# A change to a kernel

A Trainium2 kernel in raw Bass. Each change is traced through the code before it is run; then its result is given, and at the end why.

## The inputs

From the reference program:

~~~python
D_MODEL = 1024
BATCH = 1
SEQ = 1024
DEPTH = 1
DEC_BATCH = 8
DEC_SEQ = 4
PAST_LEN = 8192
PAGE_SIZE = 128
GROUP_DIM = 64
W_A = 6 * GROUP_DIM
W_B = 4 * GROUP_DIM
W_C = 6 * GROUP_DIM
D_MIX = W_A + W_B + W_C
D_IN = 2 * W_A + W_B + 3 * W_C
CONV_A_WIDTH = 31
CONV_A_HIST = CONV_A_WIDTH - 1
POOL_WINDOWS = (2, 4, 8, 16)
POOL_GROUP = W_B // len(POOL_WINDOWS)
POOL_HIST = max(POOL_WINDOWS) - 1
CONV_C_WIDTH = 3
CONV_C_HIST = CONV_C_WIDTH - 1
N_EXPERT_GROUPS = 4
EXPERTS_PER_GROUP = 4
N_EXPERTS = N_EXPERT_GROUPS * EXPERTS_PER_GROUP
TOP_K = 2
D_EXPERT = 512
LN_EPS = 1e-5
DEEPNORM_ALPHA = (2 * DEPTH) ** 0.25
DEEPNORM_BETA = (8 * DEPTH) ** -0.25
kernel_name = 'hybrid_conv_pool_shortconv_hiermoe_step'
_drawn_inputs = setup_inputs
def setup_inputs(seed: int = 0) -> dict:
    key = jax.random.key(seed)
    ks = jax.random.split(key, 32)
    f = jnp.float32
    nrm = lambda k, shape, s: jax.random.normal(k, shape, f) * s
    L = DEPTH
    return {
        'x_prompt': nrm(ks[0], (BATCH, SEQ, D_MODEL), 1.0),
        'x_sample': nrm(ks[1], (DEC_BATCH, DEC_SEQ, D_MODEL), 1.0),
        'state_conv_a': nrm(ks[2], (L, DEC_BATCH, CONV_A_HIST, W_A), 0.5),
        'state_pool_b': nrm(ks[3], (L, DEC_BATCH, POOL_HIST, W_B), 1.0),
        'state_conv_c': nrm(ks[4], (L, DEC_BATCH, CONV_C_HIST, W_C), 0.5),
        'w_in': nrm(ks[5], (L, D_MODEL, D_IN), D_MODEL ** -0.5),
        'b_in': nrm(ks[6], (L, D_IN), 0.02),
        'conv_a_w': nrm(ks[7], (L, CONV_A_WIDTH, W_A), CONV_A_WIDTH ** -0.5),
        'conv_a_b': nrm(ks[8], (L, W_A), 0.02),
        'ln_a_g': 1.0 + nrm(ks[9], (L, W_A), 0.02),
        'ln_a_b': nrm(ks[10], (L, W_A), 0.02),
        'w_pool': nrm(ks[11], (L, len(POOL_WINDOWS), POOL_GROUP, POOL_GROUP), POOL_GROUP ** -0.5),
        'pool_scale': 1.0 + nrm(ks[12], (L, W_B), 0.1),
        'conv_c_w': nrm(ks[13], (L, CONV_C_WIDTH, W_C), CONV_C_WIDTH ** -0.5),
        'w_out': nrm(ks[14], (L, D_MIX, D_MODEL), DEEPNORM_BETA * D_MIX ** -0.5),
        'b_out': nrm(ks[15], (L, D_MODEL), 0.02),
        'ln1_g': 1.0 + nrm(ks[16], (L, D_MODEL), 0.02),
        'ln1_b': nrm(ks[17], (L, D_MODEL), 0.02),
        'w_router_group': nrm(ks[18], (L, D_MODEL, N_EXPERT_GROUPS), D_MODEL ** -0.5),
        'b_router_group': nrm(ks[19], (L, N_EXPERT_GROUPS), 0.01),
        'w_router_expert': nrm(ks[20], (L, D_MODEL, N_EXPERTS), D_MODEL ** -0.5),
        'b_router_expert': nrm(ks[21], (L, N_EXPERTS), 0.01),
        'w_gate': nrm(ks[22], (L, N_EXPERTS, D_MODEL, D_EXPERT), D_MODEL ** -0.5),
        'w_up': nrm(ks[23], (L, N_EXPERTS, D_MODEL, D_EXPERT), D_MODEL ** -0.5),
        'w_down': nrm(ks[24], (L, N_EXPERTS, D_EXPERT, D_MODEL), DEEPNORM_BETA * D_EXPERT ** -0.5),
        'ln2_g': 1.0 + nrm(ks[25], (L, D_MODEL), 0.02),
        'ln2_b': nrm(ks[26], (L, D_MODEL), 0.02),
    }
def setup_inputs(seed=0):
    import zlib
    import numpy as np
    out = dict(_drawn_inputs(seed))
    spreads = {}
    factors = {'conv_a_b': 4.577,
     'ln_a_g': 20.035,
     'ln_a_b': 41.254,
     'b_out': 11.719,
     'b_router_group': 22.072,
     'b_router_expert': 20.41,
     'ln2_g': 21.992,
     'ln2_b': 21.958,
     'pool_scale': 3.786,
     'state_conv_c': 2.714}
    for name, (base, spread) in spreads.items():
        noise = np.random.default_rng([zlib.crc32(name.encode()), seed]).standard_normal(out[name].shape)
        drawn = base * np.exp(spread * noise) if base else spread * noise
        out[name] = __import__('jax').numpy.asarray(drawn.astype(out[name].dtype))
    for name, factor in factors.items():
        out[name] = (out[name] * factor).astype(out[name].dtype)
    return out
~~~

## The kernel

This version passes the check below. Parts that the changes do not touch are left out, as marked.

~~~python
from contextlib import ExitStack
import concourse.bass as bass
from concourse import mybir
F32 = mybir.dt.float32
F32R = mybir.dt.float32r
BF16 = mybir.dt.bfloat16
I32 = mybir.dt.int32
U32 = mybir.dt.uint32
ALU = mybir.AluOpType
ACT = mybir.ActivationFunctionType
AX = mybir.AxisListType.X
ds = bass.ds
P = 128
D = 1024
SEQ, DECB, DECT = 1024, 8, 4
NS = DECB * DECT
TOK = SEQ + NS
KD = D // P
NT = (TOK + P - 1) // P
# ... lines 20 to 28 left out
NG, EPG = 4, 4
NE = NG * EPG
F = 512
# ... lines 32 to 34 left out
MAXT = (2 * TOK + NE * (P - 1)) // P
# ... lines 36 to 55 left out
def build(nc, x_prompt, x_sample, st_a, st_b, st_c, w_in, b_in, conv_a_w, conv_a_b, ln_a_g, ln_a_b,
# ... lines 57 to 62 left out
    yp, ys = y_p[0], y_s.rearrange("b t d -> (b t) d")
    with ExitStack() as ctx:
# ... lines 65 to 67 left out
        def S(name):
            if name not in sems:
                sems[name] = ctx.enter_context(nc.semaphore(name))
            return sems[name]
# ... lines 72 to 79 left out
        NTI = sb("NTI", [P, 2 * NE], I32)
# ... lines 81 to 90 left out
        wrt = const(KD * (NG + NE))
        brt = const(NG + NE)
# ... lines 93 to 146 left out
        OHB = mx(2 * NT * NE).rearrange("p (k i e) -> p k i e", k=2, i=NT)
        OH1, OH2 = (OHB[:, k].rearrange("p i (g j) -> p i g j", g=NG) for k in range(2))
        prod = mx(NT * NE).rearrange("p (i g j) -> p i g j", i=NT, g=NG)
        Mb = mx(NT * NE // 2).bitcast(BF16).rearrange("p (i e) -> p i e", i=NT)
        ntf, inc, exc, ci, ci2 = (mx(NE) for _ in range(5))
# ... lines 152 to 167 left out
        scat, scat_s = (mx(1).bitcast(U32) for _ in range(2))
# ... lines 169 to 171 left out
        xg, yrow, hid = F2[:, 0:D], F2[:, TOK:TOK + D], F2[:, 2 * TOK:2 * TOK + F]
# ... lines 173 to 182 left out
        prods = [(mix[:, 5 + c], F2[:, TOK:2 * TOK], mix[:, 6 + c] if c < CC - 1 else gs) for c in range(CC)]
        PER_A, PER_B = P // LAS, P // LBS
        squares = F2[:, 3 * TOK:4 * TOK].rearrange("p (c t) -> p c t", c=CA)
        sample_prod = mix[:, 7, 0:DECT * DECB * TAPS].rearrange("p (t b j) -> p t b j", t=DECT, b=DECB)
        vec_rows = MIX[:, 0:2 * P].rearrange("p (s n) -> p s n", s=2)
        hist_a = MIX[:, 2 * P:2 * P + 2 * WA].rearrange("p (s n) -> p s n", s=2)
        hist_b = MIX[:, 2 * P + 2 * WA:2 * P + 2 * WA + WB]
        hist_c = MIX[:, 2 * P + 2 * WA + WB:2 * P + 3 * WA + WB]
        jobs = ([(f"m{g}", "centred", 3 * (g + 1)) for g in range(3)]
                + [("a0", "state_out_a", 1), ("a1", "state_out_a", 2), ("v0", "stdev_a", 1),
                   ("a2", "state_out_a", 3), ("a3", "state_out_a", 4), ("v1", "stdev_a", 2),
                   ("c0", "state_out_bc", 1), ("c1", "state_out_bc", 2), ("v2", "stdev_a", 3),
                   ("p00", "pool_out", 1), ("p10", "pool_out", 2), ("b01", "state_out_bc", 4), ("b2", "state_out_bc", 5)]
                + [(f"p{c}{g}", "pool_out", CB * g + c + 1) for g in range(1, 3) for c in range(CB)])
        job_no = {name: j for j, (name, _, _) in enumerate(jobs)}
        MB = {name: 6 + j % 2 for j, (name, _, _) in enumerate(jobs)}
        def misc_ready(eng, name):
            eng.wait_ge(S("misc_done"), job_no[name] + 1)
        def conv_steps(eng, c):
            eng.wait_ge(S("gate_mul"), 2 * (c + 1))
            w_all = pcA[:, c::CA].rearrange("p (o j) -> p o j", o=1).to_broadcast((P, DECB, TAPS))
            if c > 0:
                eng.wait_ge(S("sample_conv"), 2 * c)
            for t in range(DECT):
                eng.tensor_tensor(sample_prod[:, t], aS[:, c, :, t:t + TAPS], w_all, ALU.mult
                                  ).then_inc(S("sample_taps"), 1)
            sem, base = S("conv_taps"), 2 * TAPS * c
            accs = (bank(6), bank(7))
            outs = (mix[:, c, 0:512], mix[:, c, 512:SEQ])
            for j in range(TAPS):
                w = pcA[:, j * CA + c:j * CA + c + 1]
                ins_ = (aP[:, c, j:j + 512], aP[:, c, j + 512:j + SEQ])
                for h in range(2):
                    if j == 0:
                        if c > 0:
                            eng.wait_ge(sem, base - 1 + h)
                        ins = eng.tensor_scalar(accs[h], ins_[h], w, pcol(COL_CB + c), ALU.mult, ALU.add)
                    else:
                        eng.wait_ge(sem, base + 2 * (j - 1) + h + 1)
                        ins = eng.scalar_tensor_tensor(accs[h] if j < TAPS - 1 else outs[h], ins_[h], w, accs[h],
                                                       ALU.mult, ALU.add)
                    ins.then_inc(sem, 1)
                    if j == 1 and h == 1:
                        tail = mix[:, c, SEQ:]
                        eng.wait_ge(S("sample_taps"), DECT * (c + 1))
                        eng.tensor_reduce(tail.rearrange("p (b t) -> p t b", b=DECB), sample_prod, AX, ALU.add
                                          ).then_inc(S("sample_conv"), 1)
                    if j == 2 and h == 1:
                        eng.wait_ge(S("sample_conv"), 2 * c + 1)
# ... lines 232 to 239 stand in the diff
            return (xg if NORMS[k] == NT else x1c[NORMS[k]])[0:norm_rows(k)]
        def normed(k):
            b = 2 if k % 2 == 0 else 0
            return PS[0:norm_rows(k), b:b + 2, :].rearrange("p b n -> p (b n)")
        def x_bank(i):
            return 2 + 2 * (i % 3)
        def group_of(i):
            return (i * P + rows_of(i) - 1) // GRP
        N_U, N_C, N_BG = 2 * CA, 2 * CA + CB, 2 * CA + CB + 2 * CC
        def wait_lo(eng, e, u):
            eng.wait_ge(S("unit_lo"), 6 * e + u + 1)
        def lo_unit(eng, e, u):
            _h, l = unit_parts(u)
            eng.wait_ge(S("unit_hi"), 6 * e + u + 1)
            eng.tensor_tensor(by_row(u, l), raw_rows(u), by_row(u, unit_parts(u)[0].bitcast(F32)), ALU.subtract
                              ).then_inc(S("unit_lo"), 1)
        def unit_parts(u):
            if u < 4:
                return wo[:, 0, 2 * u:2 * u + 2, :], wo[:, 1, 2 * u:2 * u + 2, :]
            return wd[:, 0, 2 * (u - 4):2 * (u - 3), :], wd[:, 1, 2 * (u - 4):2 * (u - 3), :]
        def unit_raw(u):
            return unit[u].rearrange("p (k n) -> p k n", k=2)
        def raw_rows(u):
            if u < 4:
                return unit[u].rearrange("p (s k f) -> p k s f", s=2, k=2)
            return unit_raw(u)
        def by_row(u, part):
            return part.rearrange("p k (s f) -> p k s f", s=2) if u < 4 else part
        def first_last(eng, e):
            return [eng.value_load(NTI[0:1, ds(e + h * NE, 1)], min_val=0, max_val=MAXT - 1) for h in range(2)]
        def expert_tiles(eng, tile):
            eng.wait_ge(S("counts_ready"), 2)
            def one(e, splits):
                first, last = first_last(eng, e)
                with eng.If(first < last):
                    with eng.Fori(first, last) as t:
                        tile(t, e, False)
                tile(last, e, splits)
            with eng.Fori(0, NE - 1) as e:
                one(e, True)
            one(NE - 1, None)
        def load_unit(sp, e, u):
            if u < 4:
                for h, w in enumerate((w_gate, w_up)):
                    src = w[0, ds(e, 1)].rearrange("a (p k) f -> p (a k) f", p=P)[:, 2 * u:2 * u + 2, :]
                    sp.dma_start(unit[u][:, h * D:(h + 1) * D].rearrange("p (k f) -> p k f", k=2), src
                                 ).then_inc(S(f"unit_raw{u}"), 16)
            else:
                v = u - 4
# ... lines 289 to 301 left out
        def _(sp):
# ... lines 303 to 360 left out
            misc_ready(sp, "b2")
            load_wo(2)
            sp.wait_ge(S("tap_products"), CC)
            load_wo(3)
            sp.wait_ge(S("state_out_bc"), 5)
            for b in range(DECB):
                r = (b % PER_B) * LBS + DECT
                sp.dma_start(nb_s[0, b], out_b[r:r + HB, b // PER_B, :]).then_inc(S("state_stored_bc"), 16)
            sp.dma_start(nb_p[0, 0], out_b[0:HB, 2, :]).then_inc(S("state_stored_bc"), 16)
            sp.wait_ge(S("win_lo"), NCH)
            sp.wait_ge(S("state_stored_a"), 16 * DECB)
            sp.wait_ge(S("state_stored_bc"), 16 * (2 * DECB + 3))
            for dst, src in ((bc_bo, b_out), (bc_g1, ln1_g), (bc_b1, ln1_b)):
                sp.dma_start(dst, src[0:1, :].to_broadcast((P, D))).then_inc(S("ln1_rows"), 16)
            misc_ready(sp, "v2")
            sp.wait_ge(S("ln_a_norm"), 9)
            load_t(0)
            sp.wait_ge(S("short_conv"), 2 * CC)
            load_t(1)
            load_t(2)
            for i in range(NT):
                sp.wait_ge(S("x1_ready"), i + 1)
                M = rows_of(i)
                sp.dma_start(x1_dram[i * P:i * P + M, :], trow[(i + 2) % 3][0:M]).then_inc(S("x1_stored"), 16)
                sp.dma_start(acc_dram[i * P:i * P + M, :], trow[(i + 2) % 3][0:M]).then_inc(S("sum_stored"), 16)
                if i == 0:
                    sp.dma_start(x1_dram[TOK:TOK + P, :], trow[2]).then_inc(S("pad_stored"), 16)
                    sp.dma_start(acc_dram[TOK:TOK + P, :], trow[2]).then_inc(S("pad_stored"), 16)
                    sp.wait_ge(S("pad_stored"), 32)
                if i + 3 < NT:
                    sp.wait_ge(S("x1_stored"), 16 * (i + 1))
                    sp.wait_ge(S("sum_stored"), 16 * (i + 1))
                    sp.wait_ge(S("x1_turned"), i + 1)
                    load_t(i + 3)
                if i == 0:
                    for u in range(4):
                        sp.wait_ge(S("wo_lo"), u + 1)
                        load_unit(sp, 0, u)
            sp.wait_ge(S("mix_lo"), NT)
            for u in (4, 5):
                load_unit(sp, 0, u)
            def load_expert(e):
                for u in range(6):
                    wait_lo(sp, e - 1, u)
                    load_unit(sp, e, u)
            load_expert(1)
            with sp.Fori(2, NE) as e:
                load_expert(e)
            for u in range(6):
                wait_lo(sp, NE - 1, u)
# ... lines 411 to 424 stand in the diff
        def _(pool):
            own = Tally(S("pool_setup"))
            def then(ins):
                pool.wait_ge(own.sem, own(ins))
            own(pool.memset(ident, 0.0))
            own(pool.memset(ones, 1.0))
            own(pool.memset(TRI[:, :, :], 1.0))
            own(pool.memset(wpool, 0.0))
            own(pool.memset(epsc, EPS))
            for a, hist in ((aP, HA), (bP, HB), (cP, HC)):
                own(pool.memset(a[:, :, 0:hist], 0.0))
            own(pool.iota(tpos, [[1, HB + 1]], base=1, channel_multiplier=0, allow_small_or_imprecise_dtypes=True))
            pool.wait_ge(own.sem, own.n)
            pool.affine_select(out=ident, in_=ident, compare_op=ALU.not_equal, fill=1.0, base=0,
                               pattern=[[-1, P]], channel_multiplier=1).then_inc(S("ident_ready"), 1)
            pool.affine_select(out=TRI[:, 0, :], in_=TRI[:, 0, :], compare_op=ALU.is_gt, fill=0.0, base=0,
                               pattern=[[1, P]], channel_multiplier=-1).then_inc(S("ident_ready"), 1)
            def win_lo(n, q):
                pool.wait_ge(S("win_hi"), n + 1)
                pool.tensor_tensor(win[:, q, 1], wraw[q].rearrange("p (k m) -> p k m", k=KD),
                                   win[:, q, 0].bitcast(F32), ALU.subtract).then_inc(S("win_lo"), 1)
            def gate_mul(m, n, P_, S_, c, hist):
                pool.wait_ge(S("projected"), n)
                pool.wait_ge(S("history_in"), 4)
                p_, s_ = P_[:, ds(c, 1), hist:hist + SEQ], S_[:, ds(c, 1), :, hist:hist + DECT]
                pool.tensor_tensor(p_, p_, gs[:, 0:SEQ].rearrange("p (a t) -> p a t", a=1), ALU.mult
                                   ).then_inc(S("gate_mul"), 1)
                pool.tensor_tensor(s_, s_, gs[:, SEQ:].rearrange("p (a b t) -> p a b t", a=1, b=DECB), ALU.mult
                                   ).then_inc(S("gate_mul"), 1)
            win_lo(0, 0)
            win_lo(1, 1)
            for g in range(4):
                h = 64 * (g % 2)
                pool.dma_start(wpool[h:h + 64, (g // 2) * P + h:(g // 2) * P + h + 64], w_pool[0, g]
                               ).then_inc(S("wpool_in"), 16)
            pool.dma_start(wrt.rearrange("p (k c) -> p k c", k=KD)[:, :, 0:NG],
                           w_rg[0].rearrange("(k p) c -> p k c", p=P)).then_inc(S("router_in"), 16)
            pool.dma_start(wrt.rearrange("p (k c) -> p k c", k=KD)[:, :, NG:NG + NE],
                           w_re[0].rearrange("(k p) c -> p k c", p=P)).then_inc(S("router_in"), 16)
            pool.dma_start(brt[:, 0:NG], b_rg[0:1, :].to_broadcast((P, NG))).then_inc(S("router_in"), 16)
            pool.dma_start(brt[:, NG:], b_re[0:1, :].to_broadcast((P, NE))).then_inc(S("router_in"), 16)
            with pool.Fori(0, CA) as c:
                win_lo(2 * c + 2, 0)
                gate_mul(c, 2 * c + 2, aP, aS, c, HA)
                win_lo(2 * c + 3, 1)
            sums = Tally(S("window_sums"))
            t, u = wsum_p, wsum_s
            def window_sum(c, i):
                lo, step = 2 ** (i + 1) - 1, 2 ** i
                a = bP[:, c] if i == 0 else t[(i - 1) % 2]
                b = bS[:, c] if i == 0 else u[(i - 1) % 2]
                if i > 0:
                    pool.wait_ge(sums.sem, sums.n)
                sums(pool.tensor_tensor(t[i % 2][:, lo:LB], a[:, lo:LB], a[:, lo - step:LB - step], ALU.add))
                sums(pool.tensor_tensor(u[i % 2][:, :, lo:LBS], b[:, :, lo:LBS], b[:, :, lo - step:LBS - step],
                                        ALU.add))
# ... lines 481 to 494 left out
            def short_conv(c):
                o, p1, p2 = prods[c]
                pool.wait_ge(S("tap_products"), c + 1)
                pool.tensor_tensor(o, o, p1, ALU.add).then_inc(S("short_conv"), 1)
                pool.wait_ge(S("short_conv"), 2 * c + 1)
                pool.tensor_tensor(o, o, p2, ALU.add).then_inc(S("short_conv"), 1)
# ... lines 501 to 532 left out
                               allow_small_or_imprecise_dtypes=True))
            pool.memset(epso, EPS / ALPHA ** 2).then_inc(S("tail_eps"), 1)
            pool.memset(carrier[:, 1:2], 0.0).then_inc(S("y_copied"), 1)
            pool.wait_ge(S("y_copied"), 1)
            pool.wait_ge(S("pad_stored"), 32)
            pool.wait_ge(S("sum_stored"), 16 * NT)
            pool.dma_start(first_dram, carrier[:, 1:2]).then_inc(S("y_stored"), 16)
            def index(t):
                pool.tensor_copy(idxc, table[:, ds(t, 1)]).then_inc(S("index_copied"), 1)
            def gather(t):
                pool.wait_ge(S("index_copied"), t + 1)
                pool.tensor_tensor(carrier[:, 0:1], epsc, epsc, ALU.add)
                pool.indirect_dma_start(xg, None, x1_dram, bass.IndirectOffsetOnAxis(ap=idxc, axis=0),
                                        bounds_check=TOK - 1, oob_is_err=False
                                        ).then_inc(S("rows_in"), 16)
            pool.wait_ge(S("table_ready"), 1)
            index(0)
            pool.wait_ge(S("x1_stored"), 16 * NT)
            gather(0)
            pool.wait_ge(S("rows_in"), 16)
            index(1)
            pool.wait_ge(S("xe_turned"), 1)
            gather(1)
            pool.wait_ge(S("rows_in"), 32)
            index(2)
            def finish_last(t):
                pool.wait_ge(S("y_stored"), 16 * t + 16)
                pool.tensor_copy(scat, table[:, ds(t, 1)]).then_inc(S("scatter_index"), 1)
                pool.wait_ge(S("scatter_index"), t + 1)
                pool.tensor_tensor(carrier[:, 2:3], epsc, epsc, ALU.add).then_inc(S("sums_ready"), 1)
                pool.wait_ge(S("rows_in"), 16 * t + 32)
                pool.tensor_tensor(carrier[:, 3:4], epsc, epsc, ALU.add)
                pool.indirect_dma_start(xg, None, acc_dram, bass.IndirectOffsetOnAxis(ap=scat, axis=0),
                                        bounds_check=TOK - 1, oob_is_err=False
                                        ).then_inc(S("last_rows"), 16)
                pool.tensor_copy(scat_s, table_s[:, ds(t, 1)]).then_inc(S("sample_index"), 1)
            def tile(t, e, last):
                if last is None:
                    finish_last(t)
                    return
                pool.wait_ge(S("xe_turned"), t + 2)
                gather(t + 2)
                pool.wait_ge(S("y_stored"), 16 * t + 16)
                pool.tensor_copy(scat, table[:, ds(t, 1)]).then_inc(S("scatter_index"), 1)
                pool.wait_ge(S("scatter_index"), t + 1)
                pool.wait_ge(S("y_copied"), t + 2)
                pool.tensor_tensor(carrier[:, 3:4], epsc, epsc, ALU.add)
                pool.indirect_dma_start(acc_dram, bass.IndirectOffsetOnAxis(ap=scat, axis=0), yrow, None,
                                        compute_op=ALU.add).then_inc(S("y_stored"), 16)
# ... lines 582 to 601 stand in the diff
                act.wait_ge(S(f"win_raw{q}"), 16 * ((n - q) // 2 + 1) if isinstance(n, int) else (n - q) * 8 + 16)
                act.activation(win[:, q, 0], wraw[q].rearrange("p (k m) -> p k m", k=KD), ACT.Copy
                               ).then_inc(S("win_hi"), 1)
            win_hi(0, 0)
            def x_hi(i, M):
                act.wait_ge(S("x_turned"), i + 1)
                for h in range(2):
                    act.activation(xT[:, 0, 4 * h:4 * h + 4, ds(i * P, M)],
                                   bank(x_bank(i) + h).rearrange("p (k m) -> p k m", k=4)[:, :, 0:M], ACT.Copy
                                   ).then_inc(S("x_hi"), 1)
            for i in range(NT):
                x_hi(i, rows_of(i))
            win_hi(1, 1)
            def evacuate(n, q, col_, func, dst_p, dst_s):
                act.wait_ge(S("multiplied"), n + 1)
                b = pcol(col_)
                for g in range(2):
                    act.activation(dst_p(g * GRP, GRP), bank(3 * q + g, GRP), func, bias=b)
                act.activation(dst_p(2 * GRP, LASTP), bank(3 * q + 2, LASTP), func, bias=b)
                act.activation(dst_s, bank(3 * q + 2, GRP)[:, LASTP:].rearrange("p (b t) -> p b t", b=DECB),
                               func, bias=b).then_inc(S("projected"), 1)
            def to_ext(n, q, col_, P_, S_, c, hist, func=ACT.Identity):
                evacuate(n, q, col_, func,
                         lambda a, m: P_[:, ds(c, 1), hist + a:hist + a + m].rearrange("p a t -> p (a t)"),
                         S_[:, ds(c, 1), :, hist:hist + DECT].rearrange("p a b t -> p (a b) t"))
            def to_gs(n, q, col_, func):
                evacuate(n, q, col_, func, lambda a, m: gs[:, a:a + m],
                         gs[:, SEQ:].rearrange("p (b t) -> p b t", b=DECB))
            act.wait_ge(S("vectors_ready"), 2)
            def gated(c):
                to_ext(2 * c, 0, BLK_VAL + c, aP, aS, c, HA)
                win_hi(2 * c + 2, 0)
                if not (isinstance(c, int) and c == 0):
                    act.wait_ge(S("gate_mul"), 2 * c)
                to_gs(2 * c + 1, 1, BLK_GATE + c, ACT.Sigmoid)
                win_hi(2 * c + 3, 1)
            gated(0)
            with act.Fori(1, CA) as c:
                gated(c)
            for q in range(CB):
                to_ext(N_U + q, q, BLK_U + q, bP, bS, q, HB)
                win_hi(N_U + q + 2, q)
            def window_scale(c):
                act.wait_ge(S("window_sums"), 4 if c == 0 else 12)
                m = mix[:, CA + c]
                for h in range(2):
                    r = slice(64 * h, 64 * h + 64)
                    w = winv[r, c:c + 1]
                    act.activation(m[r, HB + 1:SEQ], wsum_p[h][r, 2 * HB + 1:LB], ACT.Copy, scale=w)
# ... lines 651 to 760 left out
                               ACT.Copy).then_inc(S("x1T_ready"), 1)
            def hi_unit(e, u):
                h, _l = unit_parts(u)
                act.wait_ge(S(f"unit_raw{u}"), (32 if u < 4 else 16) * (e + 1))
                act.activation(by_row(u, h), raw_rows(u), ACT.Copy).then_inc(S("unit_hi"), 1)
            for i in range(NT):
                M = rows_of(i)
                if i + 2 < NT:
                    act.wait_ge(S("out_multiplied"), i + 1)
                    mix_hi(i + 2)
                if i == NT - 1:
                    act.wait_ge(S("out_multiplied"), NT)
                    hi_unit(0, 0)
                act.wait_ge(S("stats1"), i + 1)
                act.activation(sd[i % 2][0:M], mv[i % 2][0:M, 1:2], ACT.Sqrt, bias=epsc[0:M]).then_inc(S("stdev1"), 1)
                if i == NT - 1:
                    turn_copy(i - 1)
                act.wait_ge(S("norm1"), 2 * (i + 1))
                r = trow[(i + 2) % 3][0:M]
                act.activation(r, r, ACT.Identity, bias=nmr[i % 2][0:M], scale=rstd[i % 2][0:M]
                               ).then_inc(S("x1_normed"), 1)
                if 0 < i < NT - 1:
                    turn_copy(i - 1)
            for u in (1, 2):
                hi_unit(0, u)
            turn_copy(NT - 1)
            hi_unit(0, 3)
            act.wait_ge(S("logits_less"), 1)
            act.activation(g36[4], g36[3], ACT.Exp).then_inc(S("exps"), 1)
            act.wait_ge(S("logits_less"), 2)
            act.activation(g9[5], g9[4], ACT.Exp).then_inc(S("exps"), 1)
            for u in (4, 5):
                hi_unit(0, u)
            def xe_hi(t):
                act.wait_ge(S("xe_turned"), t + 1)
                act.activation(xe[:, 0], PS[:, 2:4, :].rearrange("p b (k m) -> p (b k) m", k=4), ACT.Copy
                               ).then_inc(S("xe_hi"), 1)
            for h, sem in enumerate(("half_turned", "xe_turned")):
                act.wait_ge(S(sem), 1)
                act.activation(xe[:, 0, 4 * h:4 * h + 4], bank(2 + h).rearrange("p (k m) -> p k m", k=4), ACT.Copy
                               ).then_inc(S("half_hi" if h == 0 else "xe_hi"), 1)
            def y_copy(t):
                act.wait_ge(S("unit_used"), 6 * t + 6)
                act.wait_ge(S("y_stored"), 16 * t + 16)
                act.wait_ge(S("gates_ready"), 1)
                act.activation(yrow, PS[:, 5:7, :].rearrange("p b n -> p (b n)"), ACT.Copy,
                               scale=gates[:, ds(t, 1)]).then_inc(S("y_copied"), 1)
            def norms_last(t):
                act.wait_ge(S("hidden"), 2 * t + 2)
                act.activation(warm, epso, ACT.Sqrt).then_inc(S("tail_warm"), 1)
                for k in range(NT + 1):
                    q, M, r = k % 2, norm_rows(k), norm_row(k)
                    if k == LAST_AT:
                        y_copy(t)
                    act.wait_ge(S("stats2"), k + 1)
                    act.activation(sd[q][0:M], mv[q][0:M, 1:2], ACT.Sqrt, bias=epso[0:M]).then_inc(S("stdev2"), 1)
                    act.wait_ge(S("norm2"), 2 * (k + 1))
                    if k >= 2:
                        act.wait_ge(S("out_scaled"), k - 1)
                    act.activation(normed(k), r, ACT.Identity, bias=nmr[q][0:M], scale=rstd[q][0:M]
                                   ).then_inc(S("out_normed"), 1)
            def tile(t, e, last):
                act.wait_ge(S("first_half"), t + 1)
                act.activation(hid[:, 0:256], bank(0)[:, 0:256], ACT.Silu).then_inc(S("silu_done"), 1)
                if last:
                    for u in (0, 1):
                        act.wait_ge(S("unit_used"), 6 * t + u + 1)
                        hi_unit(e + 1, u)
                act.wait_ge(S("hid_turned"), 2 * t + 1)
                act.activation(he[:, 0, 0:2, :], bank(4)[:, 0:256].rearrange("p (k m) -> p k m", k=2), ACT.Copy
                               ).then_inc(S("he_hi"), 1)
                act.wait_ge(S("unit_used"), 6 * t + 4)
                act.activation(hid[:, 256:512], bank(1)[:, 0:256], ACT.Silu).then_inc(S("silu_done"), 1)
                if last is not None:
                    xe_hi(t + 1)
                act.wait_ge(S("hid_turned"), 2 * t + 2)
                act.activation(he[:, 0, 2:4, :], bank(4)[:, 256:512].rearrange("p (k m) -> p k m", k=2), ACT.Copy
                               ).then_inc(S("he_hi"), 1)
                if last:
                    for u in (2, 3):
                        hi_unit(e + 1, u)
                if last is None:
                    norms_last(t)
                    return
                y_copy(t)
                if last:
                    for u in (4, 5):
                        hi_unit(e + 1, u)
            act.wait_ge(S("tail_eps"), 1)
            expert_tiles(act, tile)
        @block.vector
        def _(dve):
            own = Tally(S("dve_setup"))
            for c in range(CB):
                for h in range(2):
                    w = 2.0 ** (2 * c + h + 1)
                    own(dve.memset(winv[64 * h:64 * h + 64, c:c + 1], 1.0 / w))
                    own(dve.memset(wmin[64 * h:64 * h + 64, c:c + 1], w))
            dve.wait_ge(own.sem, own.n)
            dve.wait_ge(S("ident_ready"), 2)
            for c in range(CB):
                own(dve.tensor_scalar(rc[:, c], tpos, wmin[:, c:c + 1], None, ALU.min))
            dve.wait_ge(own.sem, own.n)
            dve.reciprocal(rcnt, rcnt).then_inc(S("rcnt_ready"), 1)
            def x_lo(i, M):
# ... lines 866 to 887 left out
            for g in range(3):
                misc_ready(dve, f"m{g}")
                for c in range(CA):
                    m = mix[:, c, g * GRP:(g + 1) * GRP]
                    dve.scalar_tensor_tensor(m, bank(MB[f"m{g}"], GRP), -1.0 / WA, m, ALU.mult, ALU.add
# ... lines 893 to 900 left out
            def short_mul(c, groups=range(3)):
                dve.wait_ge(S("short_conv"), 2 * (c + 1))
                for g in groups:
# ... lines 904 to 908 left out
                    dve.scalar_tensor_tensor(m, bank(3 * (c % 2) + g, GRP), pcol(BLK_BG + c), m, ALU.add, ALU.mult
# ... lines 910 to 938 left out
            def logits(i):
                M = rows_of(i)
                dve.wait_ge(S("routed"), i + 1)
                dve.tensor_tensor(L[0:M, i, :], bank(6, NG + NE, M), brt[0:M], ALU.add).then_inc(S("logits"), 1)
            for i in range(NT):
# ... lines 944 to 946 left out
                dve.scalar_tensor_tensor(r, r, ALPHA, bc_bo[0:M], ALU.mult, ALU.add).then_inc(S("residual"), 1)
                dve.wait_ge(S("residual"), i + 1)
                dve.wait_ge(S("out_multiplied"), i + 1)
                for h in range(2):
                    dve.tensor_tensor(r[:, h * 512:(h + 1) * 512], bank(out_bank(i, h), rows=M),
                                      r[:, h * 512:(h + 1) * 512], ALU.add).then_inc(S("out_taken"), 1)
# ... lines 953 to 962 left out
                dve.tensor_tensor(r, r, bc_b1[0:M], ALU.add).then_inc(S("x1_ready"), 1)
# ... lines 964 to 989 left out
            do(dve.tensor_reduce(esel, prod.rearrange("p i g j -> p i j g"), AX, ALU.add))
            first_max(esel, v1, eq, oh1, m9)
            do(dve.scalar_tensor_tensor(esel2, oh1, -3.0e38, esel, ALU.mult, ALU.add))
# ... lines 993 to 998 left out
            do(dve.tensor_tensor(Mb, flat[0], flat[1], ALU.add))
            for lo in range(NS, P, 32):
                dve.memset(Mb[lo:lo + 32, NT - 1, :], 0.0).then_inc(S("choices"), 1)
            dve.wait_ge(S("ranked"), 1)
            counts_ps = bank(7)[:, NT * NE:(NT + 1) * NE]
            ciI, ci2I = ci.bitcast(I32), ci2.bitcast(I32)
            do(dve.tensor_scalar(ciI, counts_ps, float(P - 1), None, ALU.add))
            do(dve.tensor_scalar(ci2I, ciI, 7, None, ALU.logical_shift_right))
            do(dve.tensor_scalar(ntf, ci2I, 1.0, None, ALU.max))
            do(dve.tensor_tensor_scan(inc, ones[:, 0:NE], ntf, 0.0, ALU.mult, ALU.add))
            do(dve.tensor_tensor(exc, inc, ntf, ALU.subtract))
            dve.tensor_copy(NTI[:, 0:NE], exc).then_inc(S("counts_ready"), 1)
            dve.tensor_scalar(NTI[:, NE:2 * NE], inc, -1.0, None, ALU.add).then_inc(S("counts_ready"), 1)
            ri, rhi, rlo, rlf, tcol, slf = r18
            rk = bank(7, NT * NE).rearrange("p (i e) -> p i e", i=NT)
            key = prod.rearrange("p i g j -> p i (g j)")
            do(dve.scalar_tensor_tensor(key, exc.rearrange("p (o e) -> p o e", o=1).to_broadcast((P, NT, NE)), float(P),
                                        rk, ALU.mult, ALU.add))
            do(dve.tensor_tensor(OHB, OHB, key.rearrange("p (k i) e -> p k i e", k=1).to_broadcast((P, 2, NT, NE)),
                                 ALU.mult))
            do(dve.tensor_reduce(slf, OHB, AX, ALU.add))
# ... lines 1020 to 1025 left out
            do(dve.tensor_scalar(slf, rlf, -1.0, tokid[:, NT:], ALU.mult, ALU.add))
# ... lines 1027 to 1037 left out
                                  ALU.is_equal).then_inc(S("one_hot"), 1)
            dve.wait_ge(S("exps"), 2)
            do(dve.tensor_reduce(gsum, ge, AX, ALU.add))
            do(dve.reciprocal(gp, gsum))
            do(dve.tensor_scalar(rs, ex, ALPHA, ALPHA, ALU.mult, ALU.add))
            do(dve.reciprocal(rs, rs))
            do(dve.tensor_tensor(wgt[:, 0], rs, gp, ALU.mult))
            do(dve.tensor_tensor(wgt[:, 1], wgt[:, 0], ex, ALU.mult))
            dve.wait_ge(S("table_sum"), 1)
            do(dve.tensor_copy(tabf, bank(6, 2 * NTAB)))
            dve.scalar_tensor_tensor(table, tabf[:, 0:NTAB], padc, tabf[:, NTAB:], ALU.add, ALU.add
                                     ).then_inc(S("table_ready"), 1)
            part = [wpart[0][:, 0], wpart[0][:, 1], wpart[1][:, 0]]
            do(dve.tensor_copy(part[0], wgt))
            do(dve.tensor_tensor(wrem[0], wgt, part[0], ALU.subtract))
            do(dve.tensor_copy(part[1], wrem[0]))
            do(dve.tensor_tensor(part[2], wrem[0], part[1], ALU.subtract))
            for h in range(3):
                dve.tensor_tensor(otw[:, :, :, h, :], ohe,
                                  part[h].rearrange("p k (i m) -> p k i m", m=1).to_broadcast(four), ALU.mult
                                  ).then_inc(S("gate_hot"), 1)
            lo_unit(dve, 0, 1)
            lo_unit(dve, 0, 2)
            def xe_lo(t):
                dve.wait_ge(S("xe_hi"), t + 1)
                dve.tensor_tensor(xe[:, 1], PS[:, 2:4, :].rearrange("p b (k m) -> p (b k) m", k=4),
                                  xe[:, 0].bitcast(F32), ALU.subtract).then_inc(S("xe_lo"), 1)
            for h, sem in enumerate(("half_hi", "xe_hi")):
                dve.wait_ge(S(sem), 1)
                ins = dve.tensor_tensor(xe[:, 1, 4 * h:4 * h + 4], bank(2 + h).rearrange("p (k m) -> p k m", k=4),
                                        xe[:, 0, 4 * h:4 * h + 4].bitcast(F32), ALU.subtract)
            ins.then_inc(S("xe_lo"), 1)
            dve.wait_ge(S("gate_sum"), 1)
            do(dve.tensor_copy(gatep, bank(7, 3 * NTAB)))
            do(dve.tensor_tensor(gates, gatep[:, 2 * NTAB:], gatep[:, NTAB:2 * NTAB], ALU.add))
            dve.tensor_tensor(gates, gates, gatep[:, 0:NTAB], ALU.add).then_inc(S("gates_ready"), 1)
            do(dve.tensor_scalar(tabf[:, 0:NTAB], tabf[:, 0:NTAB], padc, None, ALU.add))
            do(dve.tensor_tensor(tabf[:, 0:NTAB], tabf[:, 0:NTAB], tabf[:, NTAB:], ALU.add))
            do(dve.tensor_scalar(tabf[:, NTAB:], tabf[:, 0:NTAB], float(SEQ), 4096.0, ALU.is_lt, ALU.mult))
            dve.scalar_tensor_tensor(table_s, tabf[:, 0:NTAB], -float(SEQ), tabf[:, NTAB:], ALU.add, ALU.add
                                     ).then_inc(S("sample_table"), 1)
            for u in (3, 4, 5):
                lo_unit(dve, 0, u)
            def finish(k):
                dve.wait_ge(S("out_normed"), k + 1)
                dve.tensor_tensor(norm_row(k), normed(k), bc_g2[0:norm_rows(k)], ALU.mult
                                  ).then_inc(S("out_scaled"), 1)
            def norms_last(t):
                dve.wait_ge(S("ln2_rows"), 32)
# ... lines 1087 to 1095 stand in the diff
                    stats(k, r, "2")
                    if k > 0:
                        finish(k - 1)
                    dve.wait_ge(S("stdev2"), k + 1)
                    dve.reciprocal(rstd[q][0:M], sd[q][0:M]).then_inc(S("norm2"), 1)
                    dve.wait_ge(S("norm2"), 2 * k + 1)
                    dve.tensor_scalar(nmr[q][0:M], mv[q][0:M, 0:1], rstd[q][0:M], -1.0, ALU.mult, ALU.mult
                                      ).then_inc(S("norm2"), 1)
                finish(NT)
                for k in (NT - 1, NT):
                    M, r = norm_rows(k), norm_row(k)
                    dve.wait_ge(S("out_scaled"), k + 1)
                    dve.wait_ge(S("out_ready"), k)
                    dve.tensor_tensor(r, r, bc_b2[0:M], ALU.add).then_inc(S("out_ready"), 1)
            def tile(t, e, last):
                def hidden(h):
                    dve.wait_ge(S("silu_done"), 2 * t + h + 1)
                    v = hid[:, h * 256:(h + 1) * 256]
                    dve.tensor_tensor(v, v, bank(h)[:, 256:512], ALU.mult).then_inc(S("hidden"), 1)
                def he_lo(h):
                    dve.wait_ge(S("he_hi"), 2 * t + h + 1)
                    dve.tensor_tensor(he[:, 1, 2 * h:2 * h + 2, :],
                                      bank(4)[:, h * 256:(h + 1) * 256].rearrange("p (k m) -> p k m", k=2),
                                      he[:, 0, 2 * h:2 * h + 2, :].bitcast(F32), ALU.subtract).then_inc(S("he_lo"), 1)
                hidden(0)
                if last:
                    lo_unit(dve, e + 1, 0)
                he_lo(0)
                hidden(1)
                if last:
                    lo_unit(dve, e + 1, 1)
                he_lo(1)
                if last is None:
                    norms_last(t)
                    return
                xe_lo(t + 1)
                if last:
                    for u in (2, 3, 4, 5):
                        lo_unit(dve, e + 1, u)
            expert_tiles(dve, tile)
        @block.tensor
        def _(pe):
            def turn(out, in_, n):
                return pe.transpose(out, in_, ident[0:n, 0:n])
            pe.wait_ge(S("ident_ready"), 2)
            def turn_x(i):
                M = rows_of(i)
                pe.wait_ge(S(f"x_rows{i}"), 16)
                if i >= 3:
                    pe.wait_ge(S("x_lo"), 2 * (i - 2))
# ... lines 1146 to 1281 left out
            def route(i):
# ... lines 1283 to 1287 left out
                for c in range(KD):
                    mm = pe.matmul(bank(6, NG + NE, M), x1T[:, c, 0:M], wrt[:, c * 20:(c + 1) * 20],
# ... lines 1290 to 1327 left out
            rk = bank(7, NT * NE)
            mflat = Mb.rearrange("p i e -> p (i e)")
            pe.matmul(rk, TRI[:, 0, :], mflat, start=True, stop=False, skip_group_check=True)
            for i in range(NT - 1):
                n = NT - 1 - i
                pe.matmul(rk.rearrange("p (i e) -> p i e", i=NT)[:, i + 1:, :], TRI[:, 1, :],
                          Mb[:, i:i + 1, :].to_broadcast((P, n, NE)), start=False, stop=(i == NT - 2),
                          skip_group_check=True)
            for i in range(NT):
                mm = pe.matmul(bank(7)[:, NT * NE:(NT + 1) * NE], TRI[:, 1, :], Mb[:, i, :],
# ... lines 1338 to 1346 left out
            def turn_xe(t):
                pe.wait_ge(S("rows_in"), 16 * t + 16)
                for c in range(KD):
                    mm = turn(bank(2 + c // 4)[:, (c % 4) * P:(c % 4 + 1) * P], xg[:, c:D:KD], P)
# ... lines 1351 to 1364 left out
            for c in range(KD):
                mm = turn(bank(2 + c // 4)[:, (c % 4) * P:(c % 4 + 1) * P], xg[:, c:D:KD], P)
# ... lines 1367 to 1369 left out
            def tile(t, e, last):
# ... lines 1371 to 1386 left out
                if last is not None:
                    turn_xe(t + 1)
                pe.wait_ge(S("he_lo"), 2 * t + 1)
                pe.wait_ge(S("y_copied"), t + 1)
# ... lines 1391 to 1427 left out
~~~

## The check

Each version is built for the chip and then run in the instruction-level simulator with its race detector on. The run must end, and the outputs must be finite and agree with the reference within bounds. A version can fail by a data race, a semaphore race, a deadlock, NaN or inf, wrong values, a read of memory that it has not written, or a refusal by the build. The simulator fills memory that was never written with NaN and refuses most reads of bytes that still belong to an earlier tile. The race detector takes semaphore waits and drains, with what follows from them, as order. Queue order serves between TensorE's matmuls and transposes, except in the row-tile case below; on another engine it does not order a compute instruction's write after an earlier compute instruction's read, whatever the distance. It also counts as data races, when nothing orders them, two engines on one PSUM bank and 32-partition quadrant, reads included; two matmuls from different row tiles of one tiling mode into one bank and quadrant; and two Pool instructions in which different Q7 cores both read or both write the same 16 partitions, the cores being counted from each operand's start partition. A wait on an engine's compute instruction covers its earlier compute instructions. Most reads of SBUF or PSUM bytes last written under another tensor's name are refused, padding included.

## Change 1, to the kernel above

~~~diff
--- before.py
+++ after.py
@@ -232,8 +232,8 @@
                         eng.tensor_scalar(tail, tail, pcol(COL_CB + c), None, ALU.add).then_inc(S("sample_conv"), 1)
         def out_bank(i, h):
             return ((3, 7), (0, 1))[i % 2][h]
-        LAST_AT = 5
-        NORMS = list(range(LAST_AT)) + [NT] + list(range(LAST_AT, NT))
+        NORMS = [NT - 1, 0, 1, NT] + list(range(2, NT - 1))
+        LAST_AT, LATE = NORMS.index(NT), 6
         def norm_rows(k):
             return P if NORMS[k] == NT else rows_of(NORMS[k])
         def norm_row(k):
@@ -411,14 +411,16 @@
             sp.dma_start(bc_g2, ln2_g[0:1, :].to_broadcast((P, D))).then_inc(S("ln2_rows"), 16)
             sp.dma_start(bc_b2, ln2_b[0:1, :].to_broadcast((P, D))).then_inc(S("ln2_rows"), 16)
             sp.wait_ge(S("sums_ready"), 1)
-            for i in range(NT):
+            for i in NORMS:
+                if i == NT:
+                    continue
                 M = rows_of(i)
                 sp.dma_start(x1c[i][0:M], acc_dram[i * P:i * P + M, :]).then_inc(S(f"x1_back{i}"), 16)
             for k, i in enumerate(NORMS):
                 if i < NT:
                     sp.wait_ge(S("out_ready"), k + 1)
                     sp.dma_start(ys if i == NT - 1 else yp[i * P:(i + 1) * P, :], x1c[i][0:rows_of(i)]
-                                 ).then_inc(S("stored"), 16)
+                                 ).then_inc(S("sample_stored" if i == NT - 1 else "stored"), 16)
             sp.wait_ge(S("last_stored"), 32)
             sp.wait_ge(S("stored"), 16 * NT)
         @block.gpsimd
@@ -582,20 +584,27 @@
                 pool.wait_ge(S("rows_in"), 16 * t + 48)
                 index(t + 3)
             pool.wait_ge(S("counts_ready"), 2)
+            _first, last = first_last(pool, NE - 1)
             pool.wait_ge(S("sample_table"), 1)
             expert_tiles(pool, tile)
             pool.wait_ge(S("ln2_rows"), 32)
+            pool.wait_ge(S("last_rows"), 16)
             for k in range(NT + 1 - 2):
                 M, r = norm_rows(k), norm_row(k)
+                if k == LATE:
+                    pool.wait_ge(S("out_ready"), LAST_AT + 1)
+                    pool.wait_ge(S("sample_index"), 1)
+                    pool.wait_ge(S("sample_stored"), 16)
+                    pool.indirect_dma_start(ys, bass.IndirectOffsetOnAxis(ap=scat_s, axis=0), xg, None,
+                                            bounds_check=NS - 1, oob_is_err=False).then_inc(S("last_stored"), 16)
+                if k == LAST_AT - 2:
+                    pool.wait_ge(S("y_copied"), last + 2)
+                    pool.tensor_tensor(xg, xg, yrow, ALU.add).then_inc(S("last_added"), 1)
                 pool.wait_ge(S("out_scaled"), k + 1)
                 pool.tensor_tensor(r, r, bc_b2[0:M], ALU.add).then_inc(S("out_ready"), 1)
-            pool.wait_ge(S("out_ready"), LAST_AT + 1)
-            pool.wait_ge(S("sample_index"), 1)
-            pool.wait_ge(S("stored"), 16 * NT)
+            pool.wait_ge(S("stored"), 16 * (NT - 1))
             pool.indirect_dma_start(yp, bass.IndirectOffsetOnAxis(ap=scat, axis=0), xg, None,
                                     bounds_check=SEQ - 1, oob_is_err=False).then_inc(S("last_stored"), 16)
-            pool.indirect_dma_start(ys, bass.IndirectOffsetOnAxis(ap=scat_s, axis=0), xg, None,
-                                    bounds_check=NS - 1, oob_is_err=False).then_inc(S("last_stored"), 16)
         @block.scalar
         def _(act):
             def win_hi(n, q):
@@ -1087,9 +1096,6 @@
                 for k, i in enumerate(NORMS):
                     q, M, r = k % 2, norm_rows(k), norm_row(k)
                     if i == NT:
-                        dve.wait_ge(S("last_rows"), 16)
-                        dve.wait_ge(S("y_copied"), t + 2)
-                        dve.tensor_tensor(r, r, yrow, ALU.add).then_inc(S("last_added"), 1)
                         dve.wait_ge(S("last_added"), 1)
                     else:
                         dve.wait_ge(S(f"x1_back{i}"), 16)
~~~

### Trace

1. The hunks in order.
 - `LAST_AT`/`NORMS`: the order of the final norms changes, and `LATE = 6` is new.
 - SP, loads: `x1_back{i}` DMAs are issued in `NORMS` order, skipping `NT`.
 - SP, stores: the tile `NT - 1` store into `ys` now increments `sample_stored`; the others keep `stored`. The two closing waits are context lines.
 - Pool: it loads `last` from `NTI`, waits `last_rows`, adds `yrow` to `xg` at `LAST_AT - 2`, scatters to `ys` at `LATE`, and waits `stored` at `16 * (NT - 1)` before the `yp` scatter.
 - VectorE: the `last_rows` and `y_copied` waits and the add leave `norms_last`; the `last_added` wait stays.

2. Constants. `TOK = 1024 + 32 = 1056`, so `NT = (1056 + 127) // 128 = 9`. The old list was [0,1,2,3,4,9,5,6,7,8]. The new one is [8,0,1,9] followed by 2 to 7, giving [8,0,1,9,2,3,4,5,6,7], ten entries with each tile once. `NORMS.index(9) = 3`, so `LAST_AT = 3`. `norm_rows(0)` is 32 and `norm_rows(3)` is 128.

3. Loads. Nine DMAs follow `sums_ready`, each with its own `x1_back{i}` and its own `x1c[i]`. VectorE waits on `x1_back{i}` by tile index, so issue order carries no meaning. This closes.

4. Is the Pool's new `last` valid? `first_last(pool, NE - 1)` reads `NTI[0, 15]` and `NTI[0, 31]`. Both halves are written by VectorE with `counts_ready` increments, and the Pool waits `counts_ready` 2 on the preceding line. `expert_tiles` ends with `tile(last, NE - 1, None)`, so this `last` equals the `t` of the closing tile, and `last + 2` equals the removed VectorE wait `t + 2`.

5. Does moving the add leave `xg` or `yrow` unordered? The last writer of `xg` before the add: the gather in `finish_last`, which increments `last_rows` by 16. The Pool waits that in full before the loop. `yrow` is written by `y_copy(t)`, which increments `y_copied`; the memset gave 1 and tiles 0 to `last` give `last + 1` more, so `last + 2` is the full count. VectorE reads `xg` at `k = 3` only after `last_added` 1. Both operands are SBUF, both named as before, and start at the same partition, so the Pool may read them. This access is ordered.

6. Does the early add make a cycle? The Pool at `k = 1` needs `y_copied`, which ScalarE gives at its `k = 3`. ScalarE reaches `k = 3` after its `k = 2`, which needs `stats2` 3, `norm2` 6 and `out_scaled` 1.
 - VectorE `k = 0`: loads tile 8, `norm2` reaches 2. `k = 1`: `finish(0)` gives `out_scaled` 1. `k = 2`: `finish(1)` gives 2, and `norm2` reaches 6.
 - None of these needs the Pool's loop. ScalarE then runs `y_copy`, the Pool adds, and VectorE at `k = 3` passes `last_added`.
 - Pool `k = 0` needs only `out_scaled` 1. There is no cycle here.

7. Output counting. The Pool runs `range(8)`, making `out_ready` 1 to 8 in order. VectorE then does `k = 8` and `k = 9` after waiting `out_ready` 8 and 9. SP stores entry `k` at `out_ready >= k + 1`. For `k = 0` that is tile 8 to `ys`; for `k = 9` it is tile 7. Entry 3 is skipped. All stores can be issued.

8. The `ys` scatter at `k = 6`. The waits are `out_ready` 4, which the Pool's own `k = 3` supplies and which shows the `xg` bias add finished; `sample_index` 1, which shows `scat_s` was written; and `sample_stored` 16, from the single `ys` store at SP's `k = 0`. That store depends on `out_ready` 1, already reached. The direct `ys` write has landed in full before the scatter, so no DRAM race arises. Nothing later writes `xg`.

9. The `yp` scatter. `stored` now comes from entries whose tile is 0 to 7, eight DMAs, 8 × 16 = 128. The Pool waits `16 * (NT - 1) = 128`, which is the full total. The scatter issues and `last_stored` reaches 16 + 16 = 32.

10. SP's closing waits, both unchanged: `sp.wait_ge(S("last_stored"), 32)` passes by step 9. Then `sp.wait_ge(S("stored"), 16 * NT)` asks for 9 × 16 = 144. Could anything supply the missing 16? The only printed increment of `stored` is `.then_inc(S("sample_stored" if i == NT - 1 else "stored"), 16)`, and for tile 8 it goes to the other semaphore. In the old version nine stores gave exactly 144, which matches both old waits. An additional hidden increment would have made the old Pool wait satisfiable before the last store landed, and that wait guarded `yp` and `ys` against the scatters. So 128 is the ceiling, and SP waits for 144 without end. The Trainium skill names an unsatisfiable semaphore wait as a usual cause of a hang at the kernel level.

11. Remaining places. `normed(k)` still alternates banks 2–3 and 0–1 by `k`, while `y_copy` reads banks 5–6, so moving `LAST_AT` to 3 does not bring them together. ScalarE's writes there are preceded by `hidden` at `2t + 2`, as the loop's first line says. A slot `q` used with 32 rows at `k = 0` is used with 128 at `k = 2`; `stats` lies in unprinted lines, but each row slice is written at the same `M` as it is read in the printed lines. No earlier failure shows.

12. Weighing. The new accesses, of which the Pool add of `yrow` is the riskiest, are covered by `y_copied` and `last_rows`. The leftover wait in step 10 fails on every schedule: the Pool's count was lowered to `NT - 1` but SP's stayed at `NT`. The run is expected to finish its stores and then hang on SP's last instruction.

Verdict before the run: it deadlocks (chance of passing: 3 in 100).

### Result

The version deadlocked.

~~~text
DeadlockException: Deadlock detected!
simulate(): machine quiescent with 5 timeline(s) still parked — deadlock:
  The program has branches, so an instruction said to be still to come may never run.
  Core 0: SP is stuck at I-4672 (UnconditionalBranch, just after kernel.py:422): stored (Sem159) is 128 and must be >= 144. Everything found on this core that adds to it has run; SP I-368 (DMACopy, kernel.py:422) is the last in program order.
  Core 0: PL is stuck at I-4686 (EventSemaphore, just after kernel.py:606): barrier_Pool_Activation_PE_DVE_SP_gather (Sem96) is 3 and must be >= 4. SP I-4683 (Drain, just after kernel.py:422) would add 1, but comes 1 instruction after I-4672, where SP is stuck.
  Core 0: ACT is stuck at I-4678 (EventSemaphore, just after kernel.py:829): barrier_Pool_Activation_PE_DVE_SP_release (Sem97) is 0 and must be >= 1. PL I-4687 (EventSemaphore) would add 4, but comes 1 instruction after I-4686, where PL is stuck.
  Core 0: PE is stuck at I-4680 (EventSemaphore, just after kernel.py:1401): barrier_Pool_Activation_PE_DVE_SP_release (Sem97) is 0 and must be >= 1. PL I-4687 (EventSemaphore) would add 4, but comes 1 instruction after I-4686, where PL is stuck.
  Core 0: DVE is stuck at I-4682 (EventSemaphore, just after kernel.py:1115): barrier_Pool_Activation_PE_DVE_SP_release (Sem97) is 0 and must be >= 1. PL I-4687 (EventSemaphore) would add 4, but comes 1 instruction after I-4686, where PL is stuck.
~~~

## Trying a fix

Step 10 of the trace already found this fault: SP is stuck on `stored`, which is 128 and must be >= 144. The message confirms the count, since everything found that adds to it has run; the other four engines only wait in the closing barrier. `16 * NT` in SP's last wait must become `16 * (NT - 1)`.

~~~diff
--- before.py
+++ after.py
@@ -423,5 +423,5 @@
                                  ).then_inc(S("sample_stored" if i == NT - 1 else "stored"), 16)
             sp.wait_ge(S("last_stored"), 32)
-            sp.wait_ge(S("stored"), 16 * NT)
+            sp.wait_ge(S("stored"), 16 * (NT - 1))
         @block.gpsimd
         def _(pool):
~~~

Eight stores give `stored` exactly 128, so the closing wait is met and still covers every `yp` store. The ninth store, into `ys`, is covered by the Pool's `sample_stored` wait, which comes before a scatter counted in `last_stored`. The message shows all engines at the final barrier, so no other deadlock remains. What is left is a race or a wrong value that the hang hid; the orders traced in steps 5 to 9 make that unlikely. Chance of passing: 88 in 100.

The patched version passed the check.

The patched version passed in the simulator, without a chip run, so the races and wrong values that the forecast left open did not appear. The patch cures the fault and gives up no part of the change. "The message shows all engines at the final barrier" is false: four were there, while SP stood at its last wait, one instruction before its drain. No other place needs mending.

## Why change 1 failed

The rule is plain code arithmetic: a wait above the sum of all increments never passes. Before the change all nine direct stores counted on `stored`, so both waits for `16 * NT` were exact totals. A chip would hang too, since the Trainium skill's page on debugging hangs lists unsatisfiable semaphore waits as a cause.

The trace in hindsight. The forecast was right. Step 10 decided it, with the counts of step 9, and both hold. Step 6's finding that the new order makes no cycle before the end is borne out: SP reached its closing wait and the other four engines the end barrier. Step 11 rested partly on left-out lines, as it said of `stats`. It also misplaces the wait on `hidden`: that wait is the first line of ScalarE's `norms_last`, before the loop, and it still precedes the writes of `normed(k)`. The first run reported a deadlock and nothing of values; the patched version keeps the Pool add and the scatters as they were, and it passed.

To carry over. When a change moves some increments of a semaphore to a new one, list every wait on the old semaphore on every engine, the closing waits included, and compare each with the new total.
